# Moving the depthwise convolution of the channel projection phase from the vector engine to GpSimd, with a scratch tile and later SiLU and stores

A Trainium2 kernel in raw Bass, reviewed for correctness before it was run.

## The reference

~~~python
import math
import jax
import jax.numpy as jnp
from jax import lax
import numpy as np
D_MODEL = 1024
BATCH = 1
SEQ = 2048
DEPTH = 1
DEC_BATCH = 8
DEC_SEQ = 1
PAST_LEN = 8192
PAGE_SIZE = 128
HEAD_DIM = 128
MIX_WIDTH = D_MODEL
GDN_HEADS = (MIX_WIDTH // 2) // HEAD_DIM
GDN_DK = HEAD_DIM
GDN_DV = HEAD_DIM
GDN_CONV = 4
GDN_CHUNK = 64
GDN_QK = GDN_HEADS * GDN_DK
GDN_V = GDN_HEADS * GDN_DV
GDN_CONV_CH = 2 * GDN_QK + GDN_V
DSA_HEADS = (MIX_WIDTH - GDN_V) // HEAD_DIM
DSA_KV_HEADS = 2
DSA_GROUP = DSA_HEADS // DSA_KV_HEADS
DSA_Q = DSA_HEADS * HEAD_DIM
DSA_KV = DSA_KV_HEADS * HEAD_DIM
IDX_HEADS = 8
IDX_DIM = 64
INDEX_W_SCALE = (IDX_HEADS * IDX_DIM) ** -0.5
TOPK_MAX = 256
Q_BLOCK = 128
NUM_BUCKETS = 32
MAX_DISTANCE = 128
D_FF = 2816
FFN_CONV = 3
EPS = 1e-6
_SPLIT_SIZES = (GDN_CONV_CH, GDN_V, GDN_HEADS, GDN_HEADS, DSA_Q, DSA_KV, DSA_KV, IDX_HEADS * IDX_DIM, IDX_DIM, IDX_HEADS)
D_IN = sum(_SPLIT_SIZES)
SPLIT_POINTS = tuple(int(p) for p in np.cumsum(_SPLIT_SIZES)[:-1])
kernel_name = 'hybrid_gdn_dsa_convffn_step'
def rms_norm(x, gain):
    xf = x.astype(jnp.float32)
    y = xf * lax.rsqrt(jnp.mean(xf * xf, axis=-1, keepdims=True) + EPS)
    return (y * gain.astype(jnp.float32)).astype(x.dtype)
def l2_normalize(x):
    xf = x.astype(jnp.float32)
    return xf * lax.rsqrt(jnp.sum(xf * xf, axis=-1, keepdims=True) + EPS)
def causal_dwconv(x, buf, w):
    width = w.shape[0]
    t = x.shape[1]
    xx = jnp.concatenate([buf.astype(x.dtype), x], axis=1)
    y = xx[:, 0:t, :] * w[0]
    for j in range(1, width):
        y = y + xx[:, j:j + t, :] * w[j]
    return y, xx[:, xx.shape[1] - (width - 1):, :]
def t5_bucket(rel):
    n = jnp.maximum(rel, 0)
    max_exact = NUM_BUCKETS // 2
    nf = jnp.maximum(n, 1).astype(jnp.float32)
    large = max_exact + (jnp.log(nf / max_exact) / math.log(MAX_DISTANCE / max_exact)
                         * (NUM_BUCKETS - max_exact)).astype(jnp.int32)
    large = jnp.minimum(large, NUM_BUCKETS - 1)
    return jnp.where(n < max_exact, n, large)
def gated_delta_chunked(q, k, v, g, beta, s0):
    bsz, t, nh, dk = q.shape
    dv = v.shape[-1]
    c = GDN_CHUNK
    pad = (-t) % c
    tp = t + pad
    n = tp // c
    def chunks(a):
        a = jnp.pad(a, [(0, 0), (0, pad)] + [(0, 0)] * (a.ndim - 2))
        a = a.reshape((bsz, n, c) + a.shape[2:])
        return jnp.moveaxis(a, 3, 1)
    q, k, v, g, beta = (chunks(a) for a in (q, k, v, g, beta))
    gc = jnp.cumsum(g, axis=-1)
    lower = jnp.tril(jnp.ones((c, c), dtype=bool))
    strict = jnp.tril(jnp.ones((c, c), dtype=bool), -1)
    diff = gc[..., :, None] - gc[..., None, :]
    decay = jnp.where(lower, jnp.exp(jnp.where(lower, diff, 0.0)), 0.0)
    kb = k * beta[..., None]
    a_mat = jnp.where(strict, jnp.einsum('bhnid,bhnjd->bhnij', kb, k) * decay, 0.0)
    eye = jnp.eye(c, dtype=q.dtype)
    rhs = jnp.concatenate([v * beta[..., None], kb * jnp.exp(gc)[..., None]], axis=-1)
    sol = lax.linalg.triangular_solve(a_mat + eye, rhs, left_side=True, lower=True, unit_diagonal=True)
    u, w = sol[..., :dv], sol[..., dv:]
    qk = jnp.einsum('bhnid,bhnjd->bhnij', q, k) * decay
    q_dec = q * jnp.exp(gc)[..., None]
    k_dec = k * jnp.exp(gc[..., -1:] - gc)[..., None]
    g_last = jnp.exp(gc[..., -1])
    def step(s, xs):
        q_c, k_c, u_c, w_c, qk_c, gl_c = xs
        v_new = u_c - jnp.einsum('bhck,bhkv->bhcv', w_c, s)
        o = jnp.einsum('bhck,bhkv->bhcv', q_c, s) + jnp.einsum('bhij,bhjv->bhiv', qk_c, v_new)
        s = s * gl_c[..., None, None] + jnp.einsum('bhck,bhcv->bhkv', k_c, v_new)
        return s, o
    xs = tuple(jnp.moveaxis(a, 2, 0) for a in (q_dec, k_dec, u, w, qk, g_last))
    s, o = lax.scan(step, s0, xs)
    o = jnp.transpose(o, (1, 0, 3, 2, 4)).reshape(bsz, tp, nh, dv)[:, :t]
    return o, s
def gdn_branch(qkv, z, a, b, conv_buf, s0, conv_w, a_log, dt_bias, out_gain):
    bsz, t, _ = qkv.shape
    c, new_buf = causal_dwconv(qkv, conv_buf, conv_w)
    c = jax.nn.silu(c)
    q, k, v = jnp.split(c, [GDN_QK, 2 * GDN_QK], axis=-1)
    q = l2_normalize(q.reshape(bsz, t, GDN_HEADS, GDN_DK)) * (GDN_DK ** -0.5)
    k = l2_normalize(k.reshape(bsz, t, GDN_HEADS, GDN_DK))
    v = v.reshape(bsz, t, GDN_HEADS, GDN_DV).astype(jnp.float32)
    g = -jnp.exp(a_log.astype(jnp.float32)) * jax.nn.softplus(a.astype(jnp.float32) + dt_bias.astype(jnp.float32))
    beta = jax.nn.sigmoid(b.astype(jnp.float32))
    o, s = gated_delta_chunked(q, k, v, g, beta, s0.astype(jnp.float32))
    o = rms_norm(o, out_gain) * jax.nn.silu(z.reshape(bsz, t, GDN_HEADS, GDN_DV).astype(jnp.float32))
    return o.reshape(bsz, t, GDN_V).astype(qkv.dtype), new_buf, s.astype(qkv.dtype)
def gather_rows(rows, idx):
    return jax.vmap(lambda r, i: r[i])(rows, idx)
def paged_gather(pool, page_table, new_rows, sel):
    past_len = page_table.shape[1] * PAGE_SIZE
    li = jnp.minimum(sel, past_len - 1)
    page = jax.vmap(lambda pt, p: pt[p])(page_table, li // PAGE_SIZE)
    from_pool = pool[page * PAGE_SIZE + li % PAGE_SIZE]
    from_new = gather_rows(new_rows, jnp.clip(sel - past_len, 0, new_rows.shape[1] - 1))
    is_past = (sel < past_len).reshape(sel.shape + (1,) * (new_rows.ndim - 2))
    return jnp.where(is_past, from_pool.astype(new_rows.dtype), from_new)
def dsa_attend(q_pos, q, iq, iw, ik_all, gather_kv, n_sel, rel_bias):
    bsz, tq = q.shape[:2]
    k_pos = jnp.arange(ik_all.shape[1], dtype=jnp.int32)
    rel = jax.nn.relu(jnp.einsum('bthd,bsd->bths', iq, ik_all).astype(jnp.float32))
    score = jnp.einsum('bths,bth->bts', rel, iw.astype(jnp.float32))
    score = jnp.where(k_pos[None, None, :] <= q_pos[None, :, None], score, -jnp.inf)
    _, sel = lax.top_k(score, n_sel)
    k_sel, v_sel = gather_kv(sel)
    qg = q.reshape(bsz, tq, DSA_KV_HEADS, DSA_GROUP, HEAD_DIM)
    logits = jnp.einsum('btkgd,btskd->btkgs', qg, k_sel).astype(jnp.float32) * (HEAD_DIM ** -0.5)
    bias = rel_bias[t5_bucket(q_pos[None, :, None] - sel)]
    bias = bias.reshape(bsz, tq, n_sel, DSA_KV_HEADS, DSA_GROUP).transpose(0, 1, 3, 4, 2)
    logits = logits + bias.astype(jnp.float32)
    valid = (sel <= q_pos[None, :, None])[:, :, None, None, :]
    p = jax.nn.softmax(jnp.where(valid, logits, -jnp.inf), axis=-1)
    o = jnp.einsum('btkgs,btskd->btkgd', p.astype(v_sel.dtype), v_sel)
    return o.reshape(bsz, tq, DSA_Q)
def over_query_blocks(fn, q_pos, *arrs):
    bsz, t = arrs[0].shape[:2]
    if t <= Q_BLOCK or t % Q_BLOCK:
        return fn(q_pos, *arrs)
    nb = t // Q_BLOCK
    def split(a):
        return jnp.moveaxis(a.reshape((a.shape[0], nb, Q_BLOCK) + a.shape[2:]), 1, 0)
    out = lax.map(lambda xs: fn(*xs), (q_pos.reshape(nb, Q_BLOCK),) + tuple(split(a) for a in arrs))
    return jnp.moveaxis(out, 0, 1).reshape((bsz, t) + out.shape[3:])
def setup_inputs(seed: int = 0) -> dict:
    key = jax.random.key(seed)
    ks = jax.random.split(key, 24)
    f32 = jnp.float32
    n_pages = PAST_LEN // PAGE_SIZE
    n_used = DEC_BATCH * n_pages
    n_pool = (n_used * 5) // 4
    def nrm(k, shape, scale=1.0):
        return jax.random.normal(k, shape, f32) * scale
    def gain(k, shape):
        return 1.0 + 0.02 * jax.random.normal(k, shape, f32)
    dt = jnp.exp(jax.random.uniform(ks[14], (DEPTH, GDN_HEADS), f32, math.log(1e-3), math.log(1e-1)))
    return {
        'x_prompt': nrm(ks[0], (BATCH, SEQ, D_MODEL)),
        'x_sample': nrm(ks[1], (DEC_BATCH, DEC_SEQ, D_MODEL)),
        'cache_k': nrm(ks[2], (DEPTH, n_pool, PAGE_SIZE, DSA_KV_HEADS, HEAD_DIM)),
        'cache_v': nrm(ks[3], (DEPTH, n_pool, PAGE_SIZE, DSA_KV_HEADS, HEAD_DIM)),
        'cache_idx_k': nrm(ks[4], (DEPTH, n_pool, PAGE_SIZE, IDX_DIM)),
        'state_gdn': nrm(ks[5], (DEPTH, DEC_BATCH, GDN_HEADS, GDN_DK, GDN_DV), 0.1),
        'state_gdn_conv': nrm(ks[6], (DEPTH, DEC_BATCH, GDN_CONV - 1, GDN_CONV_CH)),
        'state_ffn_conv': nrm(ks[7], (DEPTH, DEC_BATCH, FFN_CONV - 1, 2 * D_FF)),
        'page_table': jax.random.permutation(ks[8], n_pool)[:n_used].reshape(DEC_BATCH, n_pages).astype(jnp.int32),
        'rel_bias': nrm(ks[9], (NUM_BUCKETS, DSA_HEADS), 0.5),
        'norm_mix': gain(ks[10], (DEPTH, D_MODEL)),
        'w_in': nrm(ks[11], (DEPTH, D_MODEL, D_IN), D_MODEL ** -0.5),
        'gdn_conv_w': nrm(ks[12], (DEPTH, GDN_CONV, GDN_CONV_CH), GDN_CONV ** -0.5),
        'gdn_a_log': jnp.log(jax.random.uniform(ks[13], (DEPTH, GDN_HEADS), f32, 1.0, 16.0)),
        'gdn_dt_bias': dt + jnp.log(-jnp.expm1(-dt)),
        'gdn_out_norm': gain(ks[15], (DEPTH, GDN_DV)),
        'q_norm': gain(ks[16], (DEPTH, HEAD_DIM)),
        'k_norm': gain(ks[17], (DEPTH, HEAD_DIM)),
        'w_out': nrm(ks[18], (DEPTH, MIX_WIDTH, D_MODEL), MIX_WIDTH ** -0.5),
        'norm_ffn': gain(ks[19], (DEPTH, D_MODEL)),
        'w_up': nrm(ks[20], (DEPTH, D_MODEL, 2 * D_FF), D_MODEL ** -0.5),
        'ffn_conv_w': nrm(ks[21], (DEPTH, FFN_CONV, 2 * D_FF), FFN_CONV ** -0.5),
        'ffn_conv_b': nrm(ks[22], (DEPTH, 2 * D_FF), 0.02),
        'w_down': nrm(ks[23], (DEPTH, D_FF, D_MODEL), D_FF ** -0.5),
    }
def reference(x_prompt, x_sample, cache_k, cache_v, cache_idx_k, state_gdn, state_gdn_conv, state_ffn_conv,
              page_table, rel_bias, norm_mix, w_in, gdn_conv_w, gdn_a_log, gdn_dt_bias, gdn_out_norm,
              q_norm, k_norm, w_out, norm_ffn, w_up, ffn_conv_w, ffn_conv_b, w_down):
    def layer(l, x, gdn_buf, gdn_s, ffn_buf, dsa_fn):
        bsz, t, _ = x.shape
        h = rms_norm(x, norm_mix[l])
        proj = jnp.einsum('btd,de->bte', h, w_in[l])
        qkv, z, a, b, dq, dk, dv, iq, ik, iw = jnp.split(proj, SPLIT_POINTS, axis=-1)
        o_gdn, gdn_buf, gdn_s = gdn_branch(qkv, z, a, b, gdn_buf, gdn_s, gdn_conv_w[l], gdn_a_log[l],
                                           gdn_dt_bias[l], gdn_out_norm[l])
        q = rms_norm(dq.reshape(bsz, t, DSA_HEADS, HEAD_DIM), q_norm[l])
        k = rms_norm(dk.reshape(bsz, t, DSA_KV_HEADS, HEAD_DIM), k_norm[l])
        v = dv.reshape(bsz, t, DSA_KV_HEADS, HEAD_DIM)
        iq = iq.reshape(bsz, t, IDX_HEADS, IDX_DIM)
        iw = iw * INDEX_W_SCALE
        o_dsa = dsa_fn(l, q, k, v, iq, ik, iw)
        mixed = jnp.concatenate([o_gdn, o_dsa.astype(o_gdn.dtype)], axis=-1)
        x = x + jnp.einsum('bte,ed->btd', mixed, w_out[l])
        h = rms_norm(x, norm_ffn[l])
        u, ffn_buf = causal_dwconv(jnp.einsum('btd,df->btf', h, w_up[l]), ffn_buf, ffn_conv_w[l])
        gate, up = jnp.split(u + ffn_conv_b[l], 2, axis=-1)
        x = x + jnp.einsum('btf,fd->btd', jax.nn.silu(gate) * up, w_down[l])
        return x, (k, v, ik, gdn_s, gdn_buf, ffn_buf)
    def run_group(x, gdn_bufs, gdn_states, ffn_bufs, dsa_fn):
        outs = []
        for l in range(DEPTH):
            x, new = layer(l, x, gdn_bufs[l], gdn_states[l], ffn_bufs[l], dsa_fn)
            outs.append(new)
        return x, [jnp.stack(col) for col in zip(*outs)]
    def dsa_prompt(l, q, k, v, iq, ik, iw):
        t = q.shape[1]
        n_sel = min(TOPK_MAX, t // 4)
        pos = jnp.arange(t, dtype=jnp.int32)
        gather = lambda sel: (gather_rows(k, sel), gather_rows(v, sel))
        fn = lambda qp, qb, iqb, iwb: dsa_attend(qp, qb, iqb, iwb, ik, gather, n_sel, rel_bias)
        return over_query_blocks(fn, pos, q, iq, iw)
    def dsa_sample(l, q, k, v, iq, ik, iw):
        db, t = q.shape[:2]
        past_len = page_table.shape[1] * PAGE_SIZE
        n_sel = min(TOPK_MAX, (past_len + t) // 4)
        pos = past_len + jnp.arange(t, dtype=jnp.int32)
        ik_past = cache_idx_k[l][page_table].reshape(db, past_len, IDX_DIM)
        ik_all = jnp.concatenate([ik_past.astype(ik.dtype), ik], axis=1)
        pool_k = cache_k[l].reshape(-1, DSA_KV_HEADS, HEAD_DIM)
        pool_v = cache_v[l].reshape(-1, DSA_KV_HEADS, HEAD_DIM)
        gather = lambda sel: (paged_gather(pool_k, page_table, k, sel), paged_gather(pool_v, page_table, v, sel))
        fn = lambda qp, qb, iqb, iwb: dsa_attend(qp, qb, iqb, iwb, ik_all, gather, n_sel, rel_bias)
        return over_query_blocks(fn, pos, q, iq, iw)
    bp = x_prompt.shape[0]
    zg = jnp.zeros((bp, GDN_CONV - 1, GDN_CONV_CH), x_prompt.dtype)
    zs = jnp.zeros((bp, GDN_HEADS, GDN_DK, GDN_DV), x_prompt.dtype)
    zf = jnp.zeros((bp, FFN_CONV - 1, 2 * D_FF), x_prompt.dtype)
    y_prompt, (p_k, p_v, p_idx_k, p_gdn, p_gdn_conv, p_ffn_conv) = run_group(
        x_prompt, [zg] * DEPTH, [zs] * DEPTH, [zf] * DEPTH, dsa_prompt)
    y_sample, (s_k, s_v, s_idx_k, s_gdn, s_gdn_conv, s_ffn_conv) = run_group(
        x_sample, state_gdn_conv, state_gdn, state_ffn_conv, dsa_sample)
    return (y_prompt, y_sample, p_k, p_v, p_idx_k, p_gdn, p_gdn_conv, p_ffn_conv,
            s_k, s_v, s_idx_k, s_gdn, s_gdn_conv, s_ffn_conv)
_drawn_inputs = setup_inputs
def setup_inputs(seed=0):
    import zlib
    import numpy as np
    out = dict(_drawn_inputs(seed))
    spreads = {}
    factors = {'gdn_out_norm': 6.801,
     'q_norm': 8.0,
     'k_norm': 2.88,
     'norm_ffn': 2.784,
     'ffn_conv_b': 4.188,
     'rel_bias': 2.837}
    for name, (base, spread) in spreads.items():
        noise = np.random.default_rng([zlib.crc32(name.encode()), seed]).standard_normal(out[name].shape)
        drawn = base * np.exp(spread * noise) if base else spread * noise
        out[name] = jnp.asarray(drawn.astype(out[name].dtype))
    for name, factor in factors.items():
        out[name] = (out[name] * factor).astype(out[name].dtype)
    return out
~~~

## The kernel before

This version passed the check below.

Parts that the change does not touch are left out, as marked.

~~~python
from contextlib import ExitStack, contextmanager
import math
import numpy as np
import concourse.bass as bass
from concourse import mybir
F32 = mybir.dt.float32
F32R = mybir.dt.float32r
BF16 = mybir.dt.bfloat16
I32 = mybir.dt.int32
U32 = mybir.dt.uint32
ALU = mybir.AluOpType
ACT = mybir.ActivationFunctionType
AX = mybir.AxisListType
ds = bass.ds
P = 128
SEQ, DEC, D = 2048, 8, 1024
KD = D // P
NT = SEQ // P
TILES = NT + 1
COLS = TILES * P
TOK = SEQ + DEC
HD = 128
GH = 4
QH, KVH = 4, 2
GROUP = QH // KVH
IH, ID = 8, 64
CONV_CH = 3 * GH * HD
C_Z = CONV_CH
C_AB = C_Z + GH * HD
C_Q = C_AB + 2 * GH
C_K = C_Q + QH * HD
C_V = C_K + KVH * HD
C_IQ = C_V + KVH * HD
C_IK = C_IQ + IH * ID
C_IW = C_IK + ID
D_IN = C_IW + IH
SMALL = 2 * GH + ID + IH
GROUPS = SEQ // 512
FF = 2816
NF = FF // P
CONVW = CONV_CH // P
NSEL = 256
PAST, PAGE = 8192, 128
NPAGE = PAST // PAGE
KCOL = NPAGE + 1
NPOOL = DEC * NPAGE * 5 // 4
EPS = 1e-6
BIG = 3.4028234663852886e38
NEG = -1.0e30
INDEX_SCALE = (IH * ID) ** -0.5
SCALE = HD ** -0.5
BUCKETS = 32
# ... lines 53 to 75 left out
class Ctx:
    def __init__(self, nc, stack, name):
        self.nc, self.stack, self.name, self.all = nc, stack, name, []
    def sb(self, name, shape, dt=F32):
        return self.stack.enter_context(self.nc.sbuf_tensor(f"{self.name}_{name}", shape, dt))
    def ps(self, name, shape, dt=F32):
        return self.stack.enter_context(self.nc.psum_tensor(f"{self.name}_p_{name}", shape, dt))
    def sem(self, name):
        s = self.stack.enter_context(self.nc.semaphore(f"{self.name}_{name}"))
# ... lines 85 to 145 left out
def project(nc, K, x_prompt, x_sample, norm_mix, w_in):
    RING = 4
    with phase(nc, "proj") as (c, stack):
# ... lines 149 to 180 left out
        def _(act):
# ... lines 182 to 184 left out
            for i in range(TILES + 4):
# ... lines 186 to 196 left out
                if t is not None:
                    act.wait_ge(s_mm, t + 1)
                    act.activation(K.k[:, t, :], p_kv[t % 2][:, 0:KVH * HD], ACT.Copy)
                    act.activation(K.v[:, t, :], p_kv[t % 2][:, KVH * HD:], ACT.Copy)
# ... lines 201 to 226 left out
        def _(pe):
            for i in range(1, TILES + 3):
# ... lines 229 to 237 left out
                if t is not None:
# ... lines 239 to 245 left out
                    for k in range(KD):
                        last = pe.matmul(p_sm[t % 2][:, 0:SMALL], K.ht[:, k, t * P:(t + 1) * P], w_small[:, k, :],
                                         start=(k == 0), stop=(k == KD - 1))
                    last.then_inc(s_mm, 1)
def keys(nc, K, k_norm, outs):
    with phase(nc, "keys") as (c, stack):
# ... lines 252 to 303 left out
        def _(act):
            act.wait_ge(s_mean, 1)
            act.activation(stat[:, 2, :], stat[:, 1, :], ACT.Sqrt).then_inc(s_root, 1)
        @block.gpsimd
        def _(pool):
            pool.wait_ge(s_normed, 1)
            for t in range(TILES):
                if t >= 2:
                    pool.wait_ge(s_turn, t - 1)
                pool.tensor_copy(st[t % 2][:, 0:KVH, :], K.k[:, t, :].rearrange("p (g d) -> p g d", g=KVH))
                for half in range(2):
                    last = pool.tensor_copy(st[t % 2][:, KVH, half * ID:(half + 1) * ID], K.small[:, t, 2 * GH:2 * GH + ID])
                last.then_inc(s_st, 1)
        @block.tensor
        def _(pe):
            for t in range(TILES):
                pe.wait_ge(s_st, t + 1)
                if t >= 2:
                    pe.wait_ge(s_out, t - 1)
                for g in range(3):
                    last = pe.transpose(p_t[t % 2][:, g, :], st[t % 2][:, g, :], K.ident[:, :])
                last.then_inc(s_turn, 1)
def channels(nc, K, w_in, conv_w, conv_state, outs):
    WIDTH, BANKS = 412, 3
    ORDER = (4, 0, 1, 2, 3)
    NG = len(ORDER)
    cols_of = lambda idx: slice(ORDER[idx] * WIDTH, min((ORDER[idx] + 1) * WIDTH, TOK))
    IQS = IH // 2
    PLAIN = CONVW // 3
    PER = 3 + 2
    CHUNKS = IQS + PLAIN * PER
    FROM = IQS * NG
    def kind(c):
        if c < IQS:
            return "iq", c
        r, i = divmod(c - IQS, PER)
        return ("conv", r * 3 + i) if i < 3 else (("z", r) if i == 3 else ("q", r))
    starts = {"iq": C_IQ, "conv": 0, "z": C_Z, "q": C_Q}
    BEGIN = 10
    share = lambda u, k: ((u - BEGIN) * KD + k) / ((CHUNKS * NG - BEGIN) * KD)
    plain = lambda g: slice(g * WIDTH, min((g + 1) * WIDTH, TOK))
    with phase(nc, "chan") as (c, stack):
        w = [c.sb(f"w{b}", [P, KD, P]) for b in range(2)]
        pre = [c.sb(f"pre{b}", [P, 3 + TOK]) for b in range(2)]
        acc = [c.sb(f"acc{b}", [P, TOK]) for b in range(2)]
        past = c.sb("past", [P, CONVW, DEC * 3])
        flat = [c.sb(f"flat{b}", [P, WIDTH]) for b in range(BANKS)]
        iqs = c.sb("iqs", [P, IQS, DEC])
        taps = c.sb("taps", [P, 4, CONVW])
        rows = c.sb("rows", [DEC * 3, CONV_CH])
        p_g = [c.ps(f"g{b}", [P, 512]) for b in range(BANKS)]
        p_x = c.ps("x", [P, 512])
        s_taps, s_zero, s_step, s_state, s_past = (c.sem(n) for n in ("taps", "zero", "step", "state", "past"))
        s_held, s_iqst = c.sems("held"), c.sems("iqst", IQS)
        s_mm, s_high, s_lo, s_evac, s_hist, s_conv, s_silu = (c.sem(n) for n in ("mm", "high", "lo", "evac", "hist", "conv", "silu"))
        s_old, s_kept, s_tail = (c.sem(n) for n in ("old", "kept", "tail"))
        s_w, s_st = c.sems("w"), c.sems("st")
        s_flat = c.sems("flat", BANKS)
        held = [acc[0][:, i * KD * P:(i + 1) * KD * P].rearrange("p (k n) -> p k n", k=KD) for i in range(2)]
        sel = Select(c, K, range(1, PAIRED), s_iqst, lambda t: (((t + 1) * P - 1) // WIDTH + 1) * 32)
        wv = w_in.rearrange("(k p) n -> p k n", p=P)
        block = open_block(nc, stack, c)
        def flats(n):
            return sum(kind(m // NG)[0] in "zq" for m in range(n % BANKS, n, BANKS) if m >= FROM)
        @block.sync
        def _(sp):
            side = Beside(sel.sync(sp), sel.total())
            for i in range(4):
                sp.dma_start(taps[:, i, :], conv_w[i, :].rearrange("(m p) -> p m", p=P), allow_slow_non_contiguous=True)\
                  .then_inc(s_taps, 16)
            def load(n):
                what, m = kind(n)
                if n >= IQS:
                    sp.wait_ge(s_mm, (n - 1) * NG if n >= IQS + 2 else FROM - IQS + n - IQS + 1)
                sp.dma_start(w[n % 2][:, :, :], wv[:, :, starts[what] + m * P:starts[what] + (m + 1) * P]).then_inc(s_w[n % 2], 16)
            for i in range(2):
                load(i)
            for i in range(2):
                sp.dma_start(held[i], wv[:, :, C_IQ + (2 + i) * P:C_IQ + (3 + i) * P]).then_inc(s_held[i], 16)
            sp.dma_start(rows[:, :], conv_state).then_inc(s_past, 16)
            for u in range(FROM):
                g, m = divmod(u, IQS)
                cols, at = plain(g), m * WIDTH
                keep = min(cols.stop, SEQ) - cols.start
                side.until(share(u, KD))
                sp.wait_ge(s_lo, u + 1)
                for a, src in enumerate(pre):
                    sp.dma_start(K.d_iq2[a, 2 * m:2 * m + 2, :, cols.start:cols.start + keep].rearrange("h d n -> (h d) n"), src[:, at:at + keep])\
                      .then_inc(s_iqst[m], 16)
                if u >= FROM - IQS and u - FROM + IQS < 2:
                    load(u - FROM + IQS + IQS)
            sp.dma_start(K.d_iq[:, :, SEQ:TOK].rearrange("m p r -> p m r"), iqs[:, :, :]).then_inc(s_state, 16)
            for n in range(IQS, CHUNKS):
                what, m = kind(n)
                for idx in range(NG):
                    cols, at = cols_of(idx), n * NG + idx
                    side.until(share(at, KD))
                    if what in "zq":
                        sp.wait_ge(s_evac, at - FROM + 1)
                        dst = K.d_z if what == "z" else K.d_q
                        sp.dma_start(dst[m, :, cols], flat[at % BANKS][:, 0:cols.stop - cols.start]).then_inc(s_flat[at % BANKS], 16)
                    if idx == 3 and n > IQS and kind(n - 1)[0] == "conv":
                        v = kind(n - 1)[1]
                        sp.wait_ge(s_silu, v + 1)
                        sp.dma_start(K.d_qkv[v, :, :], acc[v % 2][:, :]).then_inc(s_st[v % 2], 16)
                if n + 2 < CHUNKS:
                    load(n + 2)
            side.rest()
            sel.finished(sp)
            sp.wait_ge(s_tail, CONVW)
            sp.dma_start(outs["p_gconv"], rows[0:3, :]).then_inc(s_state, 16)
            sp.dma_start(outs["s_gconv"][:, 2, :], rows[3:3 + DEC, :]).then_inc(s_state, 16)
            sp.dma_start(outs["s_gconv"][:, 0:2, :], conv_state.rearrange("(b j) n -> b j n", j=3)[:, 1:3, :])\
              .then_inc(s_state, 16)
            sp.wait_ge(s_state, 64)
            for b in range(2):
                sp.wait_ge(s_st[b], CONVW // 2 * 16)
            for b in range(BANKS):
                sp.wait_ge(s_flat[b], 16 * flats(CHUNKS * NG + b - CHUNKS * NG % BANKS + BANKS))
        @block.tensor
        def _(pe):
            side = Beside(sel.tensor(pe), sel.total())
            def project(u, weights, cols):
                if BANKS <= u < FROM + BANKS:
                    pe.wait_ge(s_lo, u - BANKS + 1)
                elif u >= FROM + BANKS:
                    pe.wait_ge(s_evac, u - FROM - BANKS + 1)
                for k in range(KD):
                    last = pe.matmul(p_g[u % BANKS][:, 0:cols.stop - cols.start], weights[:, k, :], K.ht[:, k, cols],
                                     start=(k == 0), stop=(k == KD - 1))
                    if k == KD - 1:
                        last.then_inc(s_mm, 1)
                    side.until(share(u, k + 1))
            for u in range(FROM):
                g, m = divmod(u, IQS)
                if g == 0:
                    pe.wait_ge(s_w[m] if m < 2 else s_held[m - 2], 16)
                project(u, w[m][:, :, :] if m < 2 else held[m - 2], plain(g))
                if u == 1:
# ... lines 443 to 446 left out
            for n in range(IQS, CHUNKS):
                what, m = kind(n)
                pe.wait_ge(s_w[n % 2], n // 2 * 16)
                for idx in range(NG):
                    project(n * NG + idx, w[n % 2][:, :, :], cols_of(idx))
                    if what == "conv" and idx == 2:
                        pe.wait_ge(s_evac, n * NG - FROM + 1)
                        pe.wait_ge(s_kept, 1)
                        if m:
                            pe.wait_ge(s_tail, m)
                        pe.transpose(p_x[0:3 + DEC, 0:P], pre[m % 2][:, SEQ:SEQ + 3 + DEC], K.ident[:, :]).then_inc(s_hist, 1)
            side.rest()
        @block.scalar
        def _(act):
            side = Beside(sel.scalar(act), sel.total())
            def take(n, idx):
                what, m = kind(n)
                cols, at = cols_of(idx), n * NG + idx
                src = p_g[at % BANKS][:, 0:cols.stop - cols.start]
                act.wait_ge(s_mm, at + 1)
                if what == "conv":
                    if m < 2 and idx == 0:
                        act.wait_ge(s_zero, 1 + m)
                    elif idx == 0:
                        act.wait_ge(s_conv, m - 1)
                        act.wait_ge(s_hist, m - 1)
                    act.activation(pre[m % 2][:, 3 + cols.start:3 + cols.stop], src, ACT.Copy).then_inc(s_evac, 1)
                else:
                    if flats(at):
                        act.wait_ge(s_flat[at % BANKS], 16 * flats(at))
                    act.activation(flat[at % BANKS][:, 0:cols.stop - cols.start], src, ACT.Silu if what == "z" else ACT.Copy)\
                       .then_inc(s_evac, 1)
            for u in range(FROM):
                g, m = divmod(u, IQS)
                cols, at = plain(g), m * WIDTH
                keep = min(cols.stop, SEQ) - cols.start
                src = p_g[u % BANKS][:, 0:cols.stop - cols.start]
                side.until(share(u, KD))
                act.wait_ge(s_mm, u + 1)
                if g:
                    act.wait_ge(s_iqst[m], g * 32)
                if keep < cols.stop - cols.start:
                    act.activation(iqs[:, m, :], src[:, keep:], ACT.Copy)
                act.activation(pre[0][:, at:at + keep].bitcast(F32R), src[:, 0:keep], ACT.Copy).then_inc(s_high, 1)
                if u == 3:
                    act.wait_ge(s_old, 1)
                    act.activation(past[:, :, :].rearrange("p v j -> p (v j)"), p_x[:, 0:CONVW * DEC * 3], ACT.Copy).then_inc(s_kept, 1)
            for n in range(IQS, CHUNKS):
                what, m = kind(n)
                for idx in range(NG):
                    side.until(share(n * NG + idx, KD))
                    take(n, idx)
                    if what == "conv" and idx == 4:
                        act.wait_ge(s_hist, m + 1)
                        act.activation(rows[0:3 + DEC, m * P:(m + 1) * P], p_x[0:3 + DEC, 0:P], ACT.Copy).then_inc(s_tail, 1)
                    if idx == 3 and n > IQS and kind(n - 1)[0] == "conv":
                        v = kind(n - 1)[1]
                        act.wait_ge(s_conv, v + 1)
                        act.activation(acc[v % 2][:, :], acc[v % 2][:, :], ACT.Silu).then_inc(s_silu, 1)
            side.rest()
        @block.vector
        def _(dve):
            step = Chain(dve, s_step)
            side = Beside(sel.vector(dve), sel.total())
            def conv(v, i):
                tap, a, t = taps[:, i, v:v + 1], acc[v % 2][:, 0:SEQ], acc[v % 2][:, SEQ:]
                old = past[:, v, :].rearrange("p (b j) -> p b j", j=3)
                if i == 0:
                    if v >= 2:
                        dve.wait_ge(s_st[v % 2], v // 2 * 16)
                    dve.tensor_scalar(a, pre[v % 2][:, 0:SEQ], tap, None, ALU.mult)
                    step(dve.tensor_scalar(t, old[:, :, 0], tap, None, ALU.mult))
                else:
                    dve.scalar_tensor_tensor(out=a, in0=pre[v % 2][:, i:SEQ + i], scalar=tap, in1=a, op0=ALU.mult, op1=ALU.add)
                    src = old[:, :, i] if i < 3 else pre[v % 2][:, 3 + SEQ:]
                    last = dve.scalar_tensor_tensor(out=t, in0=src, scalar=tap, in1=t, op0=ALU.mult, op1=ALU.add)
                    if i < 3:
                        step(last)
                    else:
                        last.then_inc(s_conv, 1)
            for u in range(FROM):
                g, m = divmod(u, IQS)
                cols, at = plain(g), m * WIDTH
                keep = min(cols.stop, SEQ) - cols.start
                side.until(share(u, KD))
                dve.wait_ge(s_high, u + 1)
                dve.tensor_tensor(pre[1][:, at:at + keep].bitcast(F32R), p_g[u % BANKS][:, 0:keep], pre[0][:, at:at + keep], ALU.subtract)\
                   .then_inc(s_lo, 1)
            for m in range(IQS):
                dve.wait_ge(s_iqst[m], NG * 32)
            dve.wait_ge(s_kept, 1)
            for b in range(2):
                dve.memset(pre[b][:, 0:3], 0.0).then_inc(s_zero, 1)
            dve.wait_ge(s_taps, 64)
            for n in range(IQS, CHUNKS):
                for idx in range(NG):
                    if idx < 4 and n > IQS and kind(n - 1)[0] == "conv":
                        if idx == 0:
                            dve.wait_ge(s_evac, n * NG - FROM)
                        conv(kind(n - 1)[1], idx)
                    side.until(share(n * NG + idx, KD))
            side.rest()
LEVELS = 7
class Events(dict):
    def __init__(self, c):
        super().__init__()
        self.c = c
    def __missing__(self, name):
        self[name] = self.c.sem(name)
        return self[name]
PAIRS = DEC // 2
SIDE = 16
QUARTERS = 4
def mix(nc, K, x_prompt, x_sample, w_out, norm_ffn):
    with phase(nc, "mix") as (c, stack):
        two = lambda name, shape, dt=F32: [c.sb(f"{name}{b}", shape, dt) for b in range(2)]
        w = c.sb("w", [P, KD, D])
        m, x, xn = two("m", [P, KD, P]), two("x", [P, D]), two("xn", [P, D])
        junk, h = c.sb("junk", [P, D], BF16), c.sb("h", [P, KD, P])
        stat = two("stat", [P, 4])
        gain = c.sb("gain", [P, KD])
        p_y = [c.ps(f"y{b}", [P, 2, 512]) for b in range(2)]
        p_t = [c.ps(f"t{b}", [P, KD, P]) for b in range(2)]
        s_w = c.sem("w")
        s_m, s_x, s_mm, s_x2, s_sum, s_mean, s_root, s_inv, s_norm, s_turn, s_ht, s_st = (
            c.sems(n) for n in "m x mm x2 sum mean root inv norm turn ht st".split())
        s_high, s_low = c.sem("high"), c.sem("low")
        block = open_block(nc, stack, c)
        LAST = NT // 2
        @block.sync
        def _(sp):
# ... lines 578 to 580 left out
            def load(j, b, n=P):
                rows = ds(j * 256 + b * P, P) if n == P else slice(SEQ, TOK)
                sp.wait_ge(s_mm[b], 4 + j)
                sp.dma_start(m[b][:, :, 0:n], K.d_mix[:, :, rows].rearrange("k p n -> p k n")).then_inc(s_m[b], 16)
                sp.wait_ge(s_norm[b], 4 + j)
                sp.wait_ge(s_st[b], 4 + j * 16)
                sp.dma_start(x[b][0:n, :], x_prompt[rows, :] if n == P else x_sample).then_inc(s_x[b], 16)
            def store(j, b, n=P):
                rows = ds(j * 256 + b * P, P) if n == P else slice(SEQ, TOK)
                sp.wait_ge(s_x2[b], 4 + j + 1)
                sp.dma_start(K.d_x2[rows, :], x[b][0:n, :]).then_inc(s_st[b], 16)
            load(0, 0)
            load(0, 1)
# ... lines 594 to 600 left out
            store(LAST, 0, DEC)
            sp.wait_ge(s_st[0], 4 + (LAST + 1) * 16)
            sp.wait_ge(s_st[1], 4 + LAST * 16)
        @block.tensor
        def _(pe):
            def multiply(j, b):
                pe.wait_ge(s_m[b], 4 + j * 16 + 16)
                pe.wait_ge(s_x2[b], 4 + j)
                for k in range(KD):
                    for half in range(2):
                        last = pe.matmul(p_y[b][:, half, :], m[b][:, k, :], w[:, k, half * 512:(half + 1) * 512],
                                         start=(k == 0), stop=(k == KD - 1))
                last.then_inc(s_mm[b], 1)
            def turn(j, b):
                pe.wait_ge(s_norm[b], 4 + j + 1)
# ... lines 616 to 656 left out
        def _(dve):
            dve.wait_ge(s_w, 4 + 32)
            def norm(j, b):
                dve.wait_ge(s_x[b], 4 + j * 16 + 16)
                dve.wait_ge(s_mm[b], 4 + j + 1)
                dve.tensor_tensor(x[b][:, :], p_y[b][:, :, :].rearrange("p a n -> p (a n)"), x[b][:, :], ALU.add)\
                   .then_inc(s_x2[b], 1)
# ... lines 664 to 682 left out
def ffn_up(nc, K, w_up, conv_w, conv_b, conv_state, outs):
    PAST = DEC * 2
    WIDTH = 412
    ORDER = (4, 0, 1, 2, 3)
    cols_of = lambda g: slice(g * WIDTH, min((g + 1) * WIDTH, TOK))
    with phase(nc, "up") as (c, stack):
# ... lines 689 to 700 left out
        S = {n: c.sem(n) for n in ("slab zero tturn taps mm free hist step silu res state").split()}
# ... lines 702 to 707 left out
        def _(sp):
            credit(sp, c)
            sp.sem_inc(S["free"], 4)
            def load(n, b):
# ... lines 712 to 714 left out
                sp.wait_ge(S["hist"], 4 + n * 2 - 2)
                sp.dma_start(past[b][0:PAST, :, :], old[:, :, ds(n * P, P)]).then_inc(s_past[b], 16)
            def store(n):
                sp.wait_ge(S["res"], 4 + n + 1)
                sp.dma_start(K.d_act[ds(n, 1), :, :].rearrange("o p n -> (o p) n"), acc[1][:, :]).then_inc(s_st, 16)
            sp.wait_ge(S["zero"], 4 + 4)
            for s in range(2):
# ... lines 722 to 724 left out
            sp.dma_start(slab[0:2 * NF, 3, :], conv_b.rearrange("(m p) -> m p", p=P)).then_inc(S["slab"], 16)
            sp.dma_start(past[0][0:PAST, :, :], old[:, :, 0:P]).then_inc(s_past[0], 16)
            load(1, 1)
            with sp.Fori(0, NF // 2 - 1) as j:
# ... lines 729 to 733 left out
            for s in range(2):
                sp.wait_ge(s_conv[s], 4 + NF)
                o, cols = s * 32, slice(s * FF, (s + 1) * FF)
                sp.dma_start(outs["p_fconv"][:, cols], rows[o:o + 2, :]).then_inc(S["state"], 16)
# ... lines 738 to 740 left out
            sp.wait_ge(S["state"], 4 + 80)
            sp.wait_ge(s_st, 4 + NF * 16)
        @block.tensor
        def _(pe):
# ... lines 745 to 748 left out
            def side(j, b, s):
                n = j * 2 + b
                pe.wait_ge(s_past[b], 4 + j * 16 + 16)
                pe.wait_ge(s_conv[s], 4 + n)
                pe.wait_ge(S["free"], 8 + n * 10 + s * 5 + 1)
                pe.transpose(p_x[s][:, 0, :], past[b][:, s, :], K.ident[:, :])
# ... lines 755 to 774 left out
        def _(act):
# ... lines 776 to 784 left out
            def copies(n, last):
                for s in range(2):
                    act.wait_ge(s_conv[s], 4 + n)
                    act.wait_ge(S["hist"], 4 + n * 2 + s - 1)
                    for u in range(5):
                        take(n, s, u)
                        if s == 1 and u == 2:
                            act.wait_ge(s_conv[0], 4 + n + 1)
                            act.activation(acc[0][:, :], acc[0][:, :], ACT.Silu).then_inc(S["silu"], 1)
                    if not last:
                        split(n + 1, s)
# ... lines 796 to 809 left out
        def _(dve):
# ... lines 811 to 813 left out
            for b in range(2):
                dve.memset(past[b][:, :, :], 0.0).then_inc(S["zero"], 1)
            dve.wait_ge(S["tturn"], 4 + 1)
            dve.tensor_copy(taps[:, :, :, :].rearrange("p i s m -> p i (s m)"), p_taps[:, :, 0:2 * NF]).then_inc(S["taps"], 1)
            dve.wait_ge(S["taps"], 4 + 1)
            step = Steps(dve, S["step"])
            with dve.Fori(0, NF) as n:
                step.enter(n, 4, NF)
                for s in range(2):
# ... lines 823 to 828 left out
                    else:
                        dve.wait_ge(s_st, 4 + n * 16)
                    dve.tensor_scalar(a, pre[s][:, 0:SEQ], tap[0], tap[3], ALU.mult, ALU.add)
                    step.link(dve.tensor_scalar(t, p_x[s][:, 0, 0:PAST:2], tap[0], tap[3], ALU.mult, ALU.add))
# ... lines 833 to 837 left out
                    dve.scalar_tensor_tensor(out=t, in0=pre[s][:, SEQ + 2:], scalar=tap[2], in1=t, op0=ALU.mult, op1=ALU.add)\
                       .then_inc(s_conv[s], 1)
                dve.wait_ge(s_conv[1], 4 + n + 1)
                dve.wait_ge(S["silu"], 4 + n + 1)
                dve.tensor_tensor(acc[1][:, :], acc[0][:, :], acc[1][:, :], ALU.mult).then_inc(S["res"], 1)
                step.leave()
def ffn_down(nc, K, w_down, outs):
    with phase(nc, "down") as (c, stack):
        H = D // 2
        CH = NF // 2
        TG = 4
        WIDE = TG * P
        NGRP = NT // TG
        PER = NT + 1
        RING, BANKS = 3, 8
        LAST = 2 * NGRP * CH
# ... lines 854 to 876 left out
        def _(sp):
# ... lines 878 to 883 left out
            def residual(i):
                rows, n = rows_of(i)
                if i >= BANKS:
                    sp.wait_ge(s_st[i % BANKS], i // BANKS * 16)
                sp.dma_start(x[i % BANKS][0:n, :], K.d_x2[rows, cols_of(i)]).then_inc(s_x[i % BANKS], 16)
            def store(i):
                rows, n = rows_of(i)
                sp.wait_ge(s_y, i + 1)
                dst = outs["y_prompt"][rows, cols_of(i)] if n == P else outs["y_sample"][:, cols_of(i)]
                sp.dma_start(dst, x[i % BANKS][0:n, :]).then_inc(s_st[i % BANKS], 16)
            for o in range(2):
                for g in range(NGRP):
# ... lines 896 to 905 left out
            for b in range(BANKS):
                sp.wait_ge(s_st[b], len(range(b, 2 * PER, BANKS)) * 16)
        @block.scalar
        def _(act):
# ... lines 910 to 914 left out
            def weights(o, k):
# ... lines 916 to 918 left out
                else:
                    act.wait_ge(s_next[k], 16)
                    act.wait_ge(s_mm, step_of(0, NGRP - 1, k) + 1)
                    src = w_next[:, 2 * k:2 * k + 2, :]
                act.activation(wh[:, 2 * k:2 * k + 2, :], src, ACT.Copy).then_inc(s_wh, 1)
            def high(t):
                act.wait_ge(s_a[t % RING], (t // RING + 1) * 16)
                if t >= RING:
                    act.wait_ge(s_mm, t - RING + 1)
                act.activation(ah[t % RING][:, :, :], a[t % RING][:, :, :], ACT.Copy).then_inc(s_ah, 1)
            for k in range(RING):
# ... lines 930 to 947 left out
        def _(pool):
            for t in range(LAST):
                pool.wait_ge(s_ah, t + 1)
                if t >= RING:
                    pool.wait_ge(s_mm, t - RING + 1)
                pool.tensor_tensor(al[t % RING][:, :, :], a[t % RING][:, :, :], ah[t % RING][:, :, :].bitcast(F32), ALU.subtract)\
                    .then_inc(s_al, 1)
# ... lines 955 to 958 left out
        def _(pe):
            for o in range(2):
                for g in range(NGRP):
                    for k in range(CH):
# ... lines 963 to 967 left out
                        for f in (2 * k, 2 * k + 1):
                            for i in tiles(o, g):
# ... lines 970 to 981 left out
                                last = pe.matmul(bank[0:m, :], lo, wh[:, f, :], start=False, stop=(f == NF - 1))
                        last.then_inc(s_mm, 1)
        @block.vector
        def _(dve):
            def low(o, k):
                dve.wait_ge(s_wh, o * CH + k + 1)
                src = w_next[:, 2 * k:2 * k + 2, :] if o else w[k % RING][:, :, :]
                dve.tensor_tensor(wl[:, 2 * k:2 * k + 2, :], src, wh[:, 2 * k:2 * k + 2, :].bitcast(F32), ALU.subtract).then_inc(s_wl, 1)
            def add(o, g):
                dve.wait_ge(s_mm, step_of(o, g, CH - 1) + 1)
                for i in tiles(o, g):
                    n = rows_of(i)[1]
# ... lines 994 to 1006 left out
PAIRED = NT // 2
class Select:
    RING = 3
# ... lines 1010 to 1048 left out
    def sync(self, sp):
        S = self.S
# ... lines 1051 to 1067 left out
    def tensor(self, pe):
        S = self.S
# ... lines 1070 to 1085 left out
    def scalar(self, act):
        S = self.S
# ... lines 1088 to 1106 left out
    def vector(self, dve):
        K, S = self.K, self.S
# ... lines 1109 to 1185 left out
class Beside:
    def __init__(self, stream, total, first=1.0):
        self.stream, self.total, self.at, self.first, self.spent = stream, total, 0.0, first, 0.0
    def until(self, share):
        while self.at < share * self.total:
            step = next(self.stream, None)
# ... lines 1192 to 1194 left out
    def spend(self, w):
        self.spent += w
        self.until(self.spent / self.first)
    def rest(self):
        for _ in self.stream:
            pass
class Attention:
    RING, LAG, DEEP = 3, 2, 3
    W_S, W_T, W_E = 1.2, 1.2, 1.6
# ... lines 1204 to 1246 left out
    def sync(self, sp, keys):
        K, S = self.K, self.S
# ... lines 1249 to 1255 left out
        for s in range(self.NS + self.LAG + 1):
# ... lines 1257 to 1271 left out
            if self.gone(s):
                o = (s - QH - self.LAG) // QH
                sp.wait_ge(S["copied"], self.outs_by(o))
                sp.dma_start(K.d_mix[GH:, :, self.rows(o)].rearrange("m p n -> p m n"), self.ot[o % 2][:, :, :]).then_inc(self.s_st[o % 2], 16)
    def load_queries(self, sp, t):
        sp.dma_start(self.qin[t % 2][:, :, :], self.K.d_q[:, :, self.rows(t)].rearrange("m p n -> p m n")).then_inc(self.s_q[t % 2], 16)
# ... lines 1278 to 1282 left out
    def finished(self, sp):
        for b in range(2):
            sp.wait_ge(self.s_st[b], len(self.tiles) // 2 * 16)
    def tensor(self, pe):
        K, S = self.K, self.S
# ... lines 1288 to 1360 left out
    def scalar(self, act):
        K, S = self.K, self.S
# ... lines 1363 to 1366 left out
        for s in range(self.NS + self.LAG + 1):
# ... lines 1368 to 1401 left out
            if self.gone(s):
                t, i = (s - QH - self.LAG) // QH, self.turns(s + 1) - 1
                act.wait_ge(S["turn"], i + 1)
                if t >= 2:
                    act.wait_ge(self.s_st[t % 2], t // 2 * 16)
                act.activation(self.ot[t % 2][:, :, :], self.p_t[:, :, :], ACT.Copy).then_inc(S["copied"], 1)
            yield self.W_E
# ... lines 1409 to 1429 left out
    def vector(self, dve):
        K, S = self.K, self.S
# ... lines 1432 to 1463 left out
    def gpsimd(self, pool):
        S = self.S
# ... lines 1466 to 1482 left out
class Delta:
    N = NT
    HW = [P, GH, P]
    W_SUMS, W_ROWS, W_TURN_K, W_TURN_V, W_BACK, W_GRAM, W_SYS = 1.6, 2.4, 2.0, 2.0, 2.0, 2.4, 3.5
    W_YV, W_PROD, W_WT, W_VNEW, W_KVO, W_NORM, W_OUT = 1.7, 2.4, 1.8, 2.6, 3.2, 2.2, 1.8
    def __init__(self, c, K, out_gain, state_out):
        self.c, self.K, self.out_gain, self.state_out = c, K, out_gain, state_out
        two = lambda name, shape: [c.sb(f"{name}{b}", shape) for b in range(2)]
        HW = self.HW
# ... lines 1492 to 1522 left out
    def sync(self, sp, side, pairs):
        S, N = self.S, self.N
# ... lines 1525 to 1530 left out
        for j in pairs:
# ... lines 1532 to 1539 left out
            for b in range(2):
                side.spend(self.W_OUT)
                n = j * 2 + b
                sp.wait_ge(S["res"], n + 1)
                sp.dma_start(self.K.d_mix[0:GH, :, n * P:(n + 1) * P].rearrange("m p n -> p m n"), self.x[b][:, :, :]).then_inc(self.s_st[b], 16)
                if j + 1 < N // 2:
                    self.load_z(sp, n + 2)
        side.rest()
        if N // 2 - 1 in pairs:
# ... lines 1549 to 1551 left out
            for b in range(2):
                sp.wait_ge(self.s_st[b], N // 2 * 16)
    def tensor(self, pe, side, pairs):
        K, S, A, B = self.K, self.S, self.A, self.B
# ... lines 1556 to 1733 left out
    def gpsimd(self, pool, side, pairs):
        K, S = self.K, self.S
# ... lines 1736 to 1781 left out
    def vector(self, dve, side, pairs):
# ... lines 1783 to 1787 left out
        for j in pairs:
# ... lines 1789 to 1828 left out
            for b in range(2):
                n = j * 2 + b
                dve.wait_ge(S["sys"], n + 1)
                if j:
                    dve.wait_ge(self.s_st[b], j * 16)
                step(dve.tensor_tensor(self.x[b][:, :, :], self.el[b][:, :, :], self.wide(K.join[:, 0, :]), ALU.mult))
                dve.tensor_tensor(self.x[b][:, :, :], self.wide(K.ident[:, :]), self.x[b][:, :, :], ALU.subtract)
# ... lines 1836 to 1883 left out
class Gates:
# ... lines 1885 to 1892 left out
    def sync(self, sp):
        sp.dma_start(self.bias[:, 0, :], self.dt_bias.broadcast_to([P, GH])).then_inc(self.S["load"], 16)
        sp.dma_start(self.bias[:, 1, :], self.a_log.broadcast_to([P, GH])).then_inc(self.S["load"], 16)
    def gpsimd(self, pool):
        pool.iota(self.rowi[:, :], pattern=[[0, P]], base=0, channel_multiplier=1)
        pool.iota(self.coli[:, :], pattern=[[1, P]], base=0, channel_multiplier=0).then_inc(self.S["iota"], 1)
# ... lines 1899 to 1926 left out
    def masks(self, dve, step, first, last):
        K = self.K
# ... lines 1929 to 1960 left out
class Sample:
    R = GH * DEC
    UNITS, PER = PAIRS * PAGE // 8, PAGE // 8
    ROUNDS = 33
    HALF = PAGE // 2
    BOXES = 2 * PAIRS
    VALS = 4
    NC = DEC * QH
    BLOCKS = QUARTERS * PAIRS
    W_PREP, W_SCORE, W_RULE, W_SEARCH, W_SLOT, W_ATTEND = 3.0, 2.6, 2.0, 2.4, 5.0, 2.4
# ... lines 1971 to 2009 left out
    def rule_tiles(self, c):
        R = self.R
# ... lines 2012 to 2048 left out
    RULE_STEPS, SLOT_STEPS, ATTEND_STEPS = 21, 13, 26
# ... lines 2050 to 2106 left out
    def gpsimd(self, pool):
        K, S = self.K, self.S
# ... lines 2109 to 2236 left out
    def score_scalar(self, act):
        S = self.S
# ... lines 2239 to 2245 left out
    def score_vector(self, dve):
        S = self.S
# ... lines 2248 to 2263 left out
    READS = 4
# ... lines 2265 to 2302 left out
    def rule_scalar(self, act):
        S, R = self.S, self.R
# ... lines 2305 to 2318 left out
    def rule_vector(self, dve, step):
# ... lines 2320 to 2344 left out
        step(dve.tensor_tensor(self.tmp[:, :], heads_of(2), pairs[:, :, 0], ALU.subtract))
        dve.tensor_tensor(self.vn[:, :], self.tmp[:, :], self.beta[:, :], ALU.mult).then_inc(S["vnew"], 1)
        dve.wait_ge(S["vnew"], 1)
        step(dve.tensor_tensor(self.tmp[:, :], bank[2][:, 64:64 + R], self.vn[:, :], ALU.mult))
# ... lines 2349 to 2525 left out
    TURN_AT = 9
    TURNS = QUARTERS * PAIRS // 2
# ... lines 2528 to 2592 left out
    def attend_scalar(self, act):
        S = self.S
# ... lines 2595 to 2696 left out
EARLY, LATE = tuple(range(4, 12)), (12, 0, 13, 1, 14, 2, 15, 3)
# ... lines 2698 to 2759 left out
def build(nc, ins, outs):
    K = Held()
    def scratch(name, shape, dt=F32):
        return nc.dram_tensor(f"scratch_{name}", shape, dt, kind="Internal").ap()
# ... lines 2764 to 2772 left out
    with ExitStack() as held:
        def keep(name, shape, dt=F32, stack=held):
            return stack.enter_context(nc.sbuf_tensor(name, shape, dt))
        K.ident, K.ones = keep("ident", [P, P]), keep("ones", [P, P])
        K.s_page = [held.enter_context(nc.semaphore(f"page{b}")) for b in range(2)]
        K.s_k, K.s_v = (held.enter_context(nc.semaphore(n)) for n in ("gathered_k", "gathered_v"))
# ... lines 2779 to 2821 left out
_OUTS = [("y_prompt", (1, SEQ, D)), ("y_sample", (DEC, 1, D)),
# ... lines 2823 to 2826 left out
_FLAT = {"y_prompt": "a t d -> (a t) d", "y_sample": "b t d -> (b t) d",
# ... lines 2828 to 2831 left out
_INS = ["x_prompt", "x_sample", "cache_k", "cache_v", "cache_idx_k", "state_gdn", "state_gdn_conv",
        "state_ffn_conv", "page_table", "rel_bias", "norm_mix", "w_in", "gdn_conv_w", "gdn_a_log", "gdn_dt_bias",
        "gdn_out_norm", "q_norm", "k_norm", "w_out", "norm_ffn", "w_up", "ffn_conv_w", "ffn_conv_b", "w_down"]
def kernel(**inputs):
# ... lines 2836 to 2839 left out
    for name in _INS:
        a = np.ascontiguousarray(inputs[name])
        arrays[f"in_{name}"] = a
        ins[name] = nc.dram_tensor(f"in_{name}", a.shape, mybir.dt.from_np(a.dtype), kind="ExternalInput").ap()
    for name, shape in _OUTS:
        outs[name] = nc.dram_tensor(f"out_{name}", shape, F32, kind="ExternalOutput").ap().rearrange(_FLAT[name])
# ... lines 2846 to 2849 left out
~~~

## The change

The four-tap causal convolution in `channels` shared the vector engine with the selection work that runs beside it. The change gives the convolution to the idle GpSimd engine, so that the vector engine is left to the `sel.vector` stream. Each fused multiply-add becomes a `tensor_scalar` into a quarter-length scratch tile `tmp` followed by a `tensor_tensor` add into `acc`. SiLU and the store of a convolved chunk move one chunk later, so that the slower engine has time to finish.

~~~diff
--- before.py
+++ after.py
@@ -324,8 +324,9 @@
                     last = pe.transpose(p_t[t % 2][:, g, :], st[t % 2][:, g, :], K.ident[:, :])
                 last.then_inc(s_turn, 1)
 def channels(nc, K, w_in, conv_w, conv_state, outs):
     WIDTH, BANKS = 412, 3
+    PART = SEQ // 4
     ORDER = (4, 0, 1, 2, 3)
     NG = len(ORDER)
     cols_of = lambda idx: slice(ORDER[idx] * WIDTH, min((ORDER[idx] + 1) * WIDTH, TOK))
     IQS = IH // 2
@@ -345,8 +346,9 @@
     with phase(nc, "chan") as (c, stack):
         w = [c.sb(f"w{b}", [P, KD, P]) for b in range(2)]
         pre = [c.sb(f"pre{b}", [P, 3 + TOK]) for b in range(2)]
         acc = [c.sb(f"acc{b}", [P, TOK]) for b in range(2)]
+        tmp = c.sb("tmp", [P, PART + DEC])
         past = c.sb("past", [P, CONVW, DEC * 3])
         flat = [c.sb(f"flat{b}", [P, WIDTH]) for b in range(BANKS)]
         iqs = c.sb("iqs", [P, IQS, DEC])
         taps = c.sb("taps", [P, 4, CONVW])
@@ -401,10 +403,10 @@
                     if what in "zq":
                         sp.wait_ge(s_evac, at - FROM + 1)
                         dst = K.d_z if what == "z" else K.d_q
                         sp.dma_start(dst[m, :, cols], flat[at % BANKS][:, 0:cols.stop - cols.start]).then_inc(s_flat[at % BANKS], 16)
-                    if idx == 3 and n > IQS and kind(n - 1)[0] == "conv":
-                        v = kind(n - 1)[1]
+                    if idx == 2 and n > IQS + 1 and kind(n - 2)[0] == "conv":
+                        v = kind(n - 2)[1]
                         sp.wait_ge(s_silu, v + 1)
                         sp.dma_start(K.d_qkv[v, :, :], acc[v % 2][:, :]).then_inc(s_st[v % 2], 16)
                 if n + 2 < CHUNKS:
                     load(n + 2)
@@ -498,33 +500,16 @@
                     take(n, idx)
                     if what == "conv" and idx == 4:
                         act.wait_ge(s_hist, m + 1)
                         act.activation(rows[0:3 + DEC, m * P:(m + 1) * P], p_x[0:3 + DEC, 0:P], ACT.Copy).then_inc(s_tail, 1)
-                    if idx == 3 and n > IQS and kind(n - 1)[0] == "conv":
-                        v = kind(n - 1)[1]
+                    if idx == 1 and n > IQS + 1 and kind(n - 2)[0] == "conv":
+                        v = kind(n - 2)[1]
                         act.wait_ge(s_conv, v + 1)
                         act.activation(acc[v % 2][:, :], acc[v % 2][:, :], ACT.Silu).then_inc(s_silu, 1)
             side.rest()
         @block.vector
         def _(dve):
-            step = Chain(dve, s_step)
             side = Beside(sel.vector(dve), sel.total())
-            def conv(v, i):
-                tap, a, t = taps[:, i, v:v + 1], acc[v % 2][:, 0:SEQ], acc[v % 2][:, SEQ:]
-                old = past[:, v, :].rearrange("p (b j) -> p b j", j=3)
-                if i == 0:
-                    if v >= 2:
-                        dve.wait_ge(s_st[v % 2], v // 2 * 16)
-                    dve.tensor_scalar(a, pre[v % 2][:, 0:SEQ], tap, None, ALU.mult)
-                    step(dve.tensor_scalar(t, old[:, :, 0], tap, None, ALU.mult))
-                else:
-                    dve.scalar_tensor_tensor(out=a, in0=pre[v % 2][:, i:SEQ + i], scalar=tap, in1=a, op0=ALU.mult, op1=ALU.add)
-                    src = old[:, :, i] if i < 3 else pre[v % 2][:, 3 + SEQ:]
-                    last = dve.scalar_tensor_tensor(out=t, in0=src, scalar=tap, in1=t, op0=ALU.mult, op1=ALU.add)
-                    if i < 3:
-                        step(last)
-                    else:
-                        last.then_inc(s_conv, 1)
             for u in range(FROM):
                 g, m = divmod(u, IQS)
                 cols, at = plain(g), m * WIDTH
                 keep = min(cols.stop, SEQ) - cols.start
@@ -536,17 +521,45 @@
                 dve.wait_ge(s_iqst[m], NG * 32)
             dve.wait_ge(s_kept, 1)
             for b in range(2):
                 dve.memset(pre[b][:, 0:3], 0.0).then_inc(s_zero, 1)
-            dve.wait_ge(s_taps, 64)
+            for u in range(FROM, CHUNKS * NG):
+                side.until(share(u, KD))
+            side.rest()
+        @block.gpsimd
+        def _(pool):
+            step = Chain(pool, s_step)
+            pool.wait_ge(s_taps, 64)
+            pool.wait_ge(s_kept, 1)
             for n in range(IQS, CHUNKS):
-                for idx in range(NG):
-                    if idx < 4 and n > IQS and kind(n - 1)[0] == "conv":
-                        if idx == 0:
-                            dve.wait_ge(s_evac, n * NG - FROM)
-                        conv(kind(n - 1)[1], idx)
-                    side.until(share(n * NG + idx, KD))
-            side.rest()
+                what, v = kind(n)
+                if what != "conv":
+                    continue
+                src, out = pre[v % 2], acc[v % 2]
+                old = past[:, v, :].rearrange("p (b j) -> p b j", j=3)
+                tap = lambda i: taps[:, i, v:v + 1]
+                last_of = lambda i: old[:, :, i] if i < 3 else src[:, 3 + SEQ:]
+                if v == 0:
+                    pool.wait_ge(s_mm, FROM)
+                if v >= 2:
+                    pool.wait_ge(s_st[v % 2], v // 2 * 16)
+                pool.wait_ge(s_evac, (n + 1) * NG - FROM)
+                pool.tensor_scalar(out[:, 0:SEQ], src[:, 0:SEQ], tap(0), None, ALU.mult)
+                pool.tensor_scalar(out[:, SEQ:], last_of(0), tap(0), None, ALU.mult)
+                for i in range(1, 4):
+                    for at in range(0, SEQ, PART):
+                        final = at + PART == SEQ
+                        if final:
+                            pool.tensor_scalar(tmp[:, PART:], last_of(i), tap(i), None, ALU.mult)
+                        step(pool.tensor_scalar(tmp[:, 0:PART], src[:, at + i:at + PART + i], tap(i), None, ALU.mult))
+                        part = out[:, at:] if final else out[:, at:at + PART]
+                        last = pool.tensor_tensor(part, part, tmp[:, :] if final else tmp[:, 0:PART], ALU.add)
+                        if not final:
+                            step(last)
+                    if i < 3:
+                        step(last)
+                    else:
+                        last.then_inc(s_conv, 1)
 LEVELS = 7
 class Events(dict):
     def __init__(self, c):
         super().__init__()
~~~

## The check

The check is the build for the chip, then a run in the instruction-level simulator with its race detector on. The run must end, and the outputs must be finite and agree with the reference within bounds. The ways it can end:

A. it passes
B. a data race: two accesses to the same memory (SBUF, PSUM or DRAM) that nothing orders, a PSUM bank conflict among them
C. a semaphore race: a wait that different increments can meet, or an increment or clear that is not ordered with a wait and can change what the wait sees
D. deadlock or hang: instructions wait on each other for ever, whether the build finds the cycle, the simulator stops, or the run times out
E. NaN or inf turns up in an output or on the way
F. wrong values: finite, but they differ from the reference by more than the check allows
G. a read of memory that was never written or still holds another tile's data, or an access out of bounds
H. the build refuses the kernel: no space, an operand or instruction that the hardware rules do not allow, or a check of the builder such as low-precision accumulation
I. the chip stops the program with an error

## The review, before the run

**Counts.** `IQS`=4, `NG`=5, `FROM`=20 and `CHUNKS`=24. The convolution chunks are n=4,5,6, 9,10,11, 14,15,16 and 19,20,21.

**acc.** Pool writes it, ACT applies SiLU in place and SP stores it.
- The last add of each v carries `last.then_inc(s_conv, 1)`, and ACT waits `s_conv, v + 1`. SP waits `s_silu, v + 1`.
- Pool's reuse waits `s_st[v % 2], v // 2 * 16`. Exactly v//2 stores of that parity precede v, and only one is in flight per semaphore.
- The last chunk, 21, is stored at n=23, so the final wait for 96 is met.
- The `held` weights inside `acc[0]` are guarded by `pool.wait_ge(s_mm, FROM)`. Safe.

**pre.** Pool waits `(n + 1) * NG - FROM`, so all five groups of the chunk have been evacuated. The zeroed columns are ordered through `s_zero`, ACT and `s_evac`. ACT refills a buffer only after `s_conv, m - 1` and `s_hist, m - 1`. Safe.

**taps and past.** They are covered by `s_taps, 64` and `s_kept, 1`. Safe.

**Deadlock.**
- At n=6, ACT's first group needs convolution 0, which needs only evacuation count 5.
- SP's wait at idx 2 follows ACT's SiLU at idx 1, and the flat stores and loads ACT needs by then are already issued.
- The vector engine loses dependencies and gains none. No cycle found.

**Shapes.** The last part is `out[:, 1536:]`, 520 columns, against `tmp[:, :]`, also 520. The furthest 512-column source slice ends at 2051 of 2059. The eight decode columns match, and `tmp[:, PART:]` is written before its only read. Safe.

**Numerics.** Multiply then add in fp32 follows the same tap order. The selection scores do not use these values.

**Space and legality.** `tmp` costs 2080 bytes per partition. The total with `Select` is not visible, so a small risk stays. No Pool operand is in PSUM.

**tmp, inside one v.** Every read after write is stepped: `step(pool.tensor_scalar(tmp[:, 0:PART], ...` precedes the add. Every overwrite after a read is stepped too, by `if not final: step(last)` and `if i < 3: step(last)`. Non-final adds touch disjoint parts of `out`, so the non-final step exists mainly to protect `tmp`.

**tmp, from one v to the next.** This place deserves the least trust. `tmp` is a single buffer.
- At i=3, the final add reads all of `tmp` and only signals `s_conv`. Pool never waits on `s_conv`.
- The next v issues two `tensor_scalar` operations on the other `acc`, neither stepped. It then overwrites `tmp[:, 0:PART]` at i=1, at=0.
- The waits between could order it indirectly, so they need numbers. For v=1, Pool waits `s_evac` ≥ 10. ACT reaches 10 at `take(5, 4)`, having waited on `s_zero` and matmuls but never on `s_conv`.
- For v=2 the wait is `s_st[0]` ≥ 16 and `s_evac` ≥ 15. Both follow convolution 0, not convolution 1.
- For v=3 it is ordered by luck: ACT waited for convolution 2 at n=8, before evacuating chunk 9. The same holds for v=6 and 9.
- So for v=1,2,4,5,7,8,10,11 only program order on GpSimd separates the read of `tmp` from its overwrite.

The Trainium skill's GPSIMD page says that an instruction's completion holds back only what waits on its semaphore, not the next Pool instruction. Each core rereads only its own partitions here, so values would probably survive. A detector that wants a semaphore between dependent instructions of one engine would still report a write after read. The kernel's own habit supports that reading: `rule_vector` waits on its own `vnew`, and the steps here guard the same hazard. A `pool.wait_ge(s_conv, v)` before the next use of `tmp` would close it. The remaining doubt is whether the detector accepts program order for a write after read.

Chances: A 0.28, B 0.57, C 0.02, D 0.03, E 0.01, F 0.02, G 0.01, H 0.05, I 0.01.

Forecast: B.

## The result

The version failed with a data race.

~~~text
RaceCondition: Single-core race (core 0)
WRITE(chan_tmp) without proper synchronization with prior op READ(chan_tmp) which is Pool instruction #95, but this WRITE is only synchronized with Pool instructions through #94.
Prior Instruction I-8978 :  PL TensorTensor wait:S[chan_step]>=23 out=[dt.float32@chan_acc0_set+1536:[[2056, 128], [1, 520]]] in=[dt.float32@chan_acc0_set+1536:[[2056, 128], [1, 520]], dt.float32@chan_tmp_set:[[520, 128], [1, 520]]] op=AluOpType.add  update:S[chan_conv]++1
Current Instruction I-8982 :  PL TensorScalarPtr out=[dt.float32@chan_tmp_set:[[520, 128], [1, 512]]] in=[dt.float32@chan_pre1_set+1:[[2059, 128], [1, 512]], dt.float32@chan_taps_set+13:[[48, 128], [1, 1]]] op0=AluOpType.mult reverse0=False op1=AluOpType.bypass reverse1=False apply_transpose=False is_tensor_scalar_addr=False is_scalar_tensor_tensor=False is_tensor_tensor_scan=False negate_second_output=False  update:S[chan_step]++1
~~~

## The repair

A later version passed the same check. Against the failing version:

~~~diff
--- before.py
+++ after.py
@@ -534,18 +534,20 @@
                 what, v = kind(n)
                 if what != "conv":
                     continue
                 src, out = pre[v % 2], acc[v % 2]
                 old = past[:, v, :].rearrange("p (b j) -> p b j", j=3)
                 tap = lambda i: taps[:, i, v:v + 1]
                 last_of = lambda i: old[:, :, i] if i < 3 else src[:, 3 + SEQ:]
                 if v == 0:
                     pool.wait_ge(s_mm, FROM)
+                if v:
+                    pool.wait_ge(s_conv, v)
                 if v >= 2:
                     pool.wait_ge(s_st[v % 2], v // 2 * 16)
                 pool.wait_ge(s_evac, (n + 1) * NG - FROM)
                 pool.tensor_scalar(out[:, 0:SEQ], src[:, 0:SEQ], tap(0), None, ALU.mult)
                 pool.tensor_scalar(out[:, SEQ:], last_of(0), tap(0), None, ALU.mult)
                 for i in range(1, 4):
                     for at in range(0, SEQ, PART):
                         final = at + PART == SEQ
                         if final:
~~~

## Why

The fault is in `tmp`, the single scratch tile that GpSimd now uses for every partial product of taps 1 to 3. Inside one convolution its reuse is ordered. From one convolution to the next it is not.

**Which instructions met.** One v makes 23 steps:
- 12 come from the `tensor_scalar` into `tmp`, for 3 taps and 4 parts.
- 9 come from the adds under `if not final: step(last)`.
- 2 come from the final adds under `if i < 3: step(last)`.

The prior instruction waits `S[chan_step]>=23`, works on `chan_acc0_set+1536` over 520 columns, and updates `chan_conv`. It is therefore the last add of v=0, at i=3. It reads all of `tmp`.

The current instruction reads `chan_pre1_set+1` and the scalar `chan_taps_set+13`. `taps` has 12 columns per tap, so 13 is i=1, v=1. The source offset of 1 gives at=0. It is the first write of `tmp` in v=1.

**Why nothing orders them.** The 23rd step, waited on before the last add, covers GpSimd instructions only up to the `tensor_scalar` in front of that add. That is the message's "only synchronized with Pool instructions through #94". The add itself is #95. It takes the branch `last.then_inc(s_conv, 1)`, and GpSimd never waits on `s_conv`.

Next in v=1 come a wait on `s_evac` and two `tensor_scalar` operations into `acc[1]` without `step`. Then `tmp` is overwritten. The `s_evac` wait is for 10, which ACT reaches after chunk 5. ACT's first wait on `s_conv` comes later, at chunk 6, so this wait proves nothing about the add.

**The repair.** `pool.wait_ge(s_conv, v)` under `if v:` is the whole change. `s_conv` is incremented only by the last add of each v, once per v, so the value v means that the last add of v-1 has completed. The wait stands before every write of the new v, and so before the next write of `tmp`. For v=0 there is no earlier read and no wait is needed.

The wait adds no cycle, because it depends only on GpSimd's own earlier instruction. It is a real ordering edge, not a setting that quiets the detector. The later version passed with it. Both added lines belong to the cure, and nothing else was changed.

**What is not settled.** The tool message names one pair. By the waits, v=2, 4, 5, 7, 8, 10 and 11 have the same gap, and v=3, 6 and 9 are ordered through ACT's SiLU wait and `s_evac`. No run shows either. No run shows what the extra wait costs in time.

## On a chip

Probably no harm on a chip. The Trainium skill's GPSIMD page says a core starts its share of the next instruction once it has finished its share of the one before, and each core here reads and rewrites only its own 16 partitions of `tmp`. That is an inference from the page and the code. No chip run is shown, and the page measures no write after read of this kind.

## The review in hindsight

The review was right, in the place and in the letter. The deciding step was to follow `tmp` past the end of one v: "At i=3, the final add reads all of `tmp` and only signals `s_conv`. Pool never waits on `s_conv`." It then tested whether other waits supplied the order by accident, and found that `s_evac` ≥ 10 for v=1 did not. The wait it proposed, `pool.wait_ge(s_conv, v)`, is the one in the repair.

Its open doubt, whether the detector accepts program order on one engine for a write after a read, is answered by the run for this pair on GpSimd: it did not.

There is a small gap. For v=1 it says that ACT had waited "on `s_zero` and matmuls". ACT also waits, among others, on `s_hist` at the end of chunk 4. That leads to the PE transpose of chunk 4, which itself waits on `s_evac` ≥ 1 and `s_kept` (its `s_tail` wait is skipped for m=0), neither of them after a convolution, so the conclusion stands.

## What to carry to other kernels

When a fused operation is split in two with a scratch tile between them, follow the scratch tile across the outer loop as well as inside the body. The last reader of one trip needs a wait or an explicit drain before the first writer of the next. A completion signal that only another engine waits on does not by itself order the engine that sent it; it does so only where a later wait of the sender leads back to it, as for v=3, 6 and 9 here. In this run the detector refused program order alone between two GpSimd instructions, even for a write after a read.
